# A change to a kernel

A Trainium2 kernel in raw Bass for eight cores. Each change is traced through the code before it is run; then its result is given, and at the end why.

## The inputs

From the reference program:

~~~python
D_MODEL = 1024
BATCH = 8
SEQ = 2048
DEPTH = 1
HEAD_DIM = 64
A_HEADS = 8
A_KV_HEADS = 2
B_HEADS = 8
B_KV_HEADS = 2
A_WIDTH = A_HEADS * HEAD_DIM
A_KV_WIDTH = A_KV_HEADS * HEAD_DIM
B_WIDTH = B_HEADS * HEAD_DIM
B_KV_WIDTH = B_KV_HEADS * HEAD_DIM
WINDOW = 128
BLOCK = 128
GRID_W = 64
ROPE_THETA = 10000.0
QK_EPS = 1e-6
LN_EPS = 1e-5
DN_ALPHA = (2.0 * DEPTH) ** 0.25
DN_BETA = (8.0 * DEPTH) ** -0.25
IN_SPLITS = (A_WIDTH, A_KV_WIDTH, A_KV_WIDTH, A_WIDTH,
             B_WIDTH, B_KV_WIDTH, B_KV_WIDTH, B_WIDTH,
             D_MODEL, D_MODEL)
IN_WIDTH = sum(IN_SPLITS)
IN_OFFSETS = tuple(int(v) for v in np.cumsum(IN_SPLITS)[:-1])
V_COLUMNS = (2, 6)
kernel_name = "hybrid_gated_window_axial_gqa_deepnorm"
def setup_inputs(seed: int = 0) -> dict:
    key = jax.random.key(seed)
    ks = jax.random.split(key, 12)
    x = jax.random.normal(ks[0], (BATCH, SEQ, D_MODEL), jnp.float32)
    col_scale = jnp.concatenate([
        jnp.full((w,), DN_BETA if i in V_COLUMNS else 1.0, jnp.float32)
        for i, w in enumerate(IN_SPLITS)])
    w_in = jax.random.normal(ks[1], (DEPTH, D_MODEL, IN_WIDTH), jnp.float32) * (D_MODEL ** -0.5) * col_scale
    b_gate = 0.02 * jax.random.normal(ks[2], (DEPTH, 2 * D_MODEL), jnp.float32)
    sink_a = 0.5 * jax.random.normal(ks[3], (DEPTH, A_HEADS), jnp.float32)
    qnorm_b = 1.0 + 0.02 * jax.random.normal(ks[4], (DEPTH, HEAD_DIM), jnp.float32)
    knorm_b = 1.0 + 0.02 * jax.random.normal(ks[5], (DEPTH, HEAD_DIM), jnp.float32)
    w_proj_a = jax.random.normal(ks[6], (DEPTH, A_WIDTH, D_MODEL), jnp.float32) * (A_WIDTH ** -0.5) * DN_BETA
    w_proj_b = jax.random.normal(ks[7], (DEPTH, B_WIDTH, D_MODEL), jnp.float32) * (B_WIDTH ** -0.5) * DN_BETA
    w_out = jax.random.normal(ks[8], (DEPTH, D_MODEL, D_MODEL), jnp.float32) * (D_MODEL ** -0.5) * DN_BETA
    ln_g = 1.0 + 0.02 * jax.random.normal(ks[9], (DEPTH, D_MODEL), jnp.float32)
    ln_b = 0.02 * jax.random.normal(ks[10], (DEPTH, D_MODEL), jnp.float32)
    return {"x": x, "w_in": w_in, "b_gate": b_gate, "sink_a": sink_a, "qnorm_b": qnorm_b,
            "knorm_b": knorm_b, "w_proj_a": w_proj_a, "w_proj_b": w_proj_b, "w_out": w_out,
            "ln_g": ln_g, "ln_b": ln_b}
~~~

## The kernel

This version passes the check below.

~~~python
import contextlib
import numpy as np
import concourse.bass as bass
import concourse.mybir as mybir
from concourse.bass_utils import run_bass_kernel_spmd
F32 = mybir.dt.float32
BF16 = mybir.dt.bfloat16
F32R = mybir.dt.float32r
AF = mybir.ActivationFunctionType
ALU = mybir.AluOpType
SEQ = 2048
DM = 1024
QK_EPS = 1e-6
LN_EPS = 1e-5
DN_ALPHA = 2.0 ** 0.25
ENGS = ("pe", "act", "dve", "pool", "sp")
DMA_POOL = {"sp": 12, "pool": 12, "act": 4}
class Op:
    __slots__ = ("idx", "eng", "fn", "dma", "deps", "signal", "cnt", "pos", "dsem", "dval")
    def __init__(self, idx, eng, fn, dma):
        self.idx = idx
        self.eng = eng
        self.fn = fn
        self.dma = dma
        self.deps = ()
        self.signal = False
        self.cnt = 0
        self.pos = 0
        self.dsem = None
        self.dval = 0
class Sched:
    def __init__(self, nc):
        self.nc = nc
        self.ops = []
        self.last_w = {}
        self.rd_eng = {}
        self.rd_dma = {}
    def op(self, eng, fn, reads=(), writes=(), dma=False):
        o = Op(len(self.ops), eng, fn, dma)
        deps = set()
        for r in reads:
            w = self.last_w.get(r)
            if w is not None:
                deps.add(w)
            if r[0] == "PS":
                deps.update(v for q, v in self.rd_eng.get(r, {}).items() if q != eng)
        for k in writes:
            w = self.last_w.get(k)
            if w is not None:
                deps.add(w)
            deps.update(self.rd_eng.get(k, {}).values())
            deps.update(self.rd_dma.get(k, ()))
        o.deps = tuple(sorted(deps))
        for r in reads:
            if dma:
                self.rd_dma.setdefault(r, []).append(o.idx)
            else:
                self.rd_eng.setdefault(r, {})[eng] = o.idx
        for k in writes:
            self.last_w[k] = o.idx
            self.rd_eng[k] = {}
            self.rd_dma[k] = []
        self.ops.append(o)
        return o
    def _need_sync(self, p, o):
        if p.eng == o.eng and not o.dma:
            if p.eng == "pe":
                return False
            if o.pos - p.pos > 8:
                return False
        return True
    def emit(self, es):
        nc = self.nc
        ops = self.ops
        streams = {e: [] for e in ENGS}
        for o in ops:
            o.pos = len(streams[o.eng])
            streams[o.eng].append(o)
        for o in ops:
            for d in o.deps:
                p = ops[d]
                if p.dma:
                    continue
                if self._need_sync(p, o):
                    p.signal = True
        for e in ENGS:
            c = 0
            for o in streams[e]:
                if o.dma:
                    continue
                if o.signal:
                    c += 1
                o.cnt = c
        esem = {e: es.enter_context(nc.semaphore(f"es_{e}")) for e in ("pe", "act", "dve", "pool")}
        dsems = {q: [es.enter_context(nc.semaphore(f"ds_{q}{i}")) for i in range(n)]
                 for q, n in DMA_POOL.items()}
        for q, n in DMA_POOL.items():
            k = 0
            for o in streams[q]:
                if o.dma:
                    o.dsem = (q, k % n)
                    o.dval = 16 * (k // n + 1)
                    k += 1
        def run_stream(e, engobj):
            waited = {}
            def wait(semkey, sem, val):
                if waited.get(semkey, 0) >= val:
                    return
                waited[semkey] = val
                engobj.wait_ge(sem, val)
            for o in streams[e]:
                for d in o.deps:
                    p = ops[d]
                    if p.dma:
                        wait(("d",) + p.dsem, dsems[p.dsem[0]][p.dsem[1]], p.dval)
                    elif self._need_sync(p, o):
                        wait(("e", p.eng), esem[p.eng], p.cnt)
                if o.dma:
                    sem = dsems[o.dsem[0]][o.dsem[1]]
                    if o.dval > 16:
                        wait(("d",) + o.dsem, sem, o.dval - 16)
                    o.fn(engobj).then_inc(sem, 16)
                else:
                    ins = o.fn(engobj)
                    if o.signal:
                        ins.then_inc(esem[e], 1)
            if e in DMA_POOL:
                last = {}
                for o in streams[e]:
                    if o.dma:
                        last[o.dsem] = o.dval
                for k, v in last.items():
                    wait(("d",) + k, dsems[k[0]][k[1]], v)
        block = es.enter_context(nc.Block())
        @block.sync
        def _(eng):
            run_stream("sp", eng)
        @block.tensor
        def _(eng):
            run_stream("pe", eng)
        @block.scalar
        def _(eng):
            run_stream("act", eng)
        @block.vector
        def _(eng):
            run_stream("dve", eng)
        @block.gpsimd
        def _(eng):
            run_stream("pool", eng)
def build_program():
    nc = bass.Bass("TRN2", target_bir_lowering=False)
    d_xT = nc.dram_tensor("xT", [4, 128, 4096], F32, kind="ExternalInput").ap()
    d_x = nc.dram_tensor("x", [SEQ, DM], F32, kind="ExternalInput").ap()
    d_ws = nc.dram_tensor("ws", [128, 8192], F32, kind="ExternalInput").ap()
    d_wg = nc.dram_tensor("wg", [7, 128, 4096], F32, kind="ExternalInput").ap()
    d_wpa = nc.dram_tensor("wpa", [128, 4096], F32, kind="ExternalInput").ap()
    d_wpb = nc.dram_tensor("wpb", [128, 4096], F32, kind="ExternalInput").ap()
    d_wo = nc.dram_tensor("wo", [128, 8192], F32, kind="ExternalInput").ap()
    d_cvec = nc.dram_tensor("cvec", [128, 20], F32, kind="ExternalInput").ap()
    d_gqk = nc.dram_tensor("gqk", [128, 128], F32, kind="ExternalInput").ap()
    d_lng = nc.dram_tensor("lng", [128, DM], F32, kind="ExternalInput").ap()
    d_lnb = nc.dram_tensor("lnb", [128, DM], F32, kind="ExternalInput").ap()
    d_cs = nc.dram_tensor("cs", [128, 1024], F32, kind="ExternalInput").ap()
    d_bias = nc.dram_tensor("biasA", [128, 8 * 384], F32, kind="ExternalInput").ap()
    d_ident = nc.dram_tensor("ident", [128, 128], F32, kind="ExternalInput").ap()
    d_out = nc.dram_tensor("out", [SEQ, DM], F32, kind="ExternalOutput").ap()
    with contextlib.ExitStack() as es:
        def sb(name, shape, dt):
            return es.enter_context(nc.sbuf_tensor(name, shape, dt))
        XT = sb("XT", [128, 4, 8, 512], BF16)
        SZR = sb("SZ", [128, 4096], F32)
        QB = sb("QB", [128, 4, 4, 512], BF16)
        KB = sb("KB", [128, SEQ], BF16)
        VX = sb("VX", [128, 16, 256], BF16)
        ONES = sb("ONES", [128, 32], BF16)
        WROT = sb("WROT", [128, 2, 8, 512], BF16)
        WR = sb("WR", [128, 8192], F32)
        PT = sb("PT", [128, 6, 2, 512], BF16)
        G = sb("G", [128, 5, 512], F32)
        O = sb("O", [128, 2, 512], F32)
        R = sb("R", [128, 2, 512], F32)
        TR = sb("TR", [128, 2, 256], F32)
        D = sb("D", [128, 2, 2, 8], F32)
        QA = sb("QA", [128, 2, 4, 512], BF16)
        KA = sb("KA", [128, SEQ], BF16)
        BIASC = sb("BIASC", [128, 8, 768], BF16)
        T = sb("T", [128, 4096], F32)
        LNG = sb("LNG", [128, DM], F32)
        LNB = sb("LNB", [128, DM], F32)
        CV = sb("CV", [128, 20], F32)
        CVH = sb("CVH", [128, 16], F32)
        ESINK = sb("ESINK", [128, 4], F32)
        IDENT = sb("IDENT", [128, 128], BF16)
        GQK = sb("GQK", [128, 128], F32)
        SS = sb("SS", [128, 2, 10], F32)
        RS = sb("RS", [128, 2, 10], F32)
        STT = sb("STT", [128, 2, 12], F32)
        MV = sb("MV", [128, 2, 2], F32)
        SM = sb("SM", [128, 2, 4], F32)
        NHALF = sb("NHALF", [128, 1], F32)
        SCR = sb("SCR", [128, 12], F32)
        PS = es.enter_context(nc.psum_tensor("PS", [128, 8, 512], F32))
        PSF = PS[:].rearrange("p b f -> p (b f)")
        WS = SZR[:].bitcast(BF16).rearrange("p (k c) -> p k c", k=8)
        SZ = SZR[:].bitcast(BF16).rearrange("p (n c t) -> p n c t", n=2, c=8)
        TAB = T[:, 0:4096].rearrange("p (a t d) -> p a t d", a=4, t=16)
        MT = T[:, 0:2048].bitcast(BF16).rearrange("p (c t) -> p c t", c=8)
        XB = [T[:, 2048 + 1024 * i:3072 + 1024 * i] for i in range(2)]
        QBF = QB[:].rearrange("p n c t -> p n (c t)").bitcast(F32)
        QAF = QA[:].rearrange("p n c t -> p n (c t)").bitcast(F32)
        XB += [QBF[:, i, :] for i in range(3)] + [QAF[:, i, :] for i in range(2)]
        WPA = WR[:, 0:2048].bitcast(BF16).rearrange("p (c o) -> p c o", c=4)
        WPB = WR[:, 2048:4096].bitcast(BF16).rearrange("p (c o) -> p c o", c=4)
        WO = WR[:, 4096:8192].bitcast(BF16).rearrange("p (c o) -> p c o", c=8)
        CS = WR[:, 0:1024].rearrange("p (a t d) -> p a t d", a=2, t=16)
        SQ = [WR[:, 1024 + 640 * i:1664 + 640 * i] for i in range(2)]
        RA = [WR[:, 2304 + 640 * i:2944 + 640 * i] for i in range(2)]
        RB = [WR[:, 3584 + 640 * i:4224 + 640 * i] for i in range(2)]
        RC = [WR[:, 4864 + 640 * i:5504 + 640 * i] for i in range(2)]
        QO = [WR[:, 6144 + 320 * i:6464 + 320 * i].bitcast(BF16) for i in range(2)]
        RG_SZ, RG_W, RG_T = ("RG", "SZ"), ("RG", "W"), ("RG", "T")
        RG_Q0, RG_Q1 = ("RG", "Q0"), ("RG", "Q1")
        RG_B = [("RG", "B", n) for n in range(4)]
        RG_B0, RG_B1, RG_B2 = RG_B[0:3]
        RG_Q = [RG_Q0, RG_Q1]
        s = Sched(nc)
        def pk(b, h=None):
            return [("PS", b, 0), ("PS", b, 1)] if h is None else [("PS", b, h)]
        def mm(out, lhsT, rhs, start, stop, reads, writes, skip=False):
            s.op("pe", lambda e: e.matmul(out, lhsT=lhsT, rhs=rhs, start=start, stop=stop, skip_group_check=skip),
                 reads=reads, writes=writes)
        def act(out, in_, func, reads, writes, bias=None, scale=None):
            kw = {}
            if bias is not None:
                kw["bias"] = bias
            if scale is not None:
                kw["scale"] = scale
            s.op("act", lambda e: e.activation(out=out, in_=in_, func=func, **kw), reads=reads, writes=writes)
        def tt(eng, out, in0, in1, op, reads, writes):
            s.op(eng, lambda e: e.tensor_tensor(out=out, in0=in0, in1=in1, op=op), reads=reads, writes=writes)
        def stt(out, in0, scalar, in1, op0, op1, reads, writes):
            s.op("dve", lambda e: e.scalar_tensor_tensor(out=out, in0=in0, scalar=scalar, in1=in1, op0=op0, op1=op1),
                 reads=reads, writes=writes)
        def dma(eng, out, in_, reads, writes):
            s.op(eng, lambda e: e.dma_start(out=out, in_=in_), reads=reads, writes=writes, dma=True)
        sw_n = [0]
        def switch(rg):
            k = sw_n[0]
            sw_n[0] += 1
            s.op("dve", lambda e: e.memset(SCR[:, k:k + 1], 0.0), writes=[rg])
        def load_ws(kc, after=()):
            dma("pool", WS[:, kc, :], d_ws[:, kc * 1024:(kc + 1) * 1024], [RG_SZ] + list(after), [("WS", kc)])
        def load_xt(n, k0, k1, after=()):
            dma("pool", XT[:, n, k0:k1, :], d_xT[n, :, k0 * 512:k1 * 512].rearrange("p (k t) -> p k t", t=512),
                list(after), [("XT", n, k) for k in range(k0, k1)])
        def wg_piece(g, slot, q):
            dma("pool", WROT[:, slot, 2 * q:2 * q + 2, :],
                d_wg[g, :, q * 1024:(q + 1) * 1024].rearrange("p (k c) -> p k c", c=512), [], [("W", slot, q)])
        bg = []
        def background(fn, tag=None):
            bg.append((tag, fn))
        slow = []
        def flush(tag):
            k = max([i for i, b_ in enumerate(bg) if b_[0] == tag], default=-1)
            for _ in range(k + 1):
                bg.pop(0)[1]()
        def load_wg(i):
            for q in range(4):
                background((lambda q: lambda: wg_piece(seq[i], i % 2, q))(q), ("WG", i))
        dma("sp", CV[:], d_cvec, [], [("CV",)])
        dma("sp", CS, d_cs.rearrange("p (a t d) -> p a t d", a=2, t=16), [RG_W], [("CS",)])
        dma("sp", GQK[:], d_gqk, [], [("GQK",)])
        load_ws(0)
        load_xt(0, 0, 2)
        load_ws(1)
        load_ws(2)
        load_xt(0, 2, 4)
        s.op("pool", lambda e: e.memset(ONES[:], 1.0), writes=[("ONES",)])
        s.op("pool", lambda e: e.memset(NHALF[:], -0.5), writes=[("NHALF",)])
        load_ws(3, [("WS", 0)])
        load_ws(4, [("WS", 0)])
        load_xt(0, 4, 6, [("WS", 1)])
        load_ws(5, [("WS", 2)])
        load_ws(6, [("XT", 0, 2)])
        load_xt(0, 6, 8, [("WS", 3)])
        load_ws(7, [("WS", 4)])
        dma("pool", IDENT[:], d_ident, [], [("IDENT",)])
        load_xt(1, 0, 4, [("WS", 5)])
        load_xt(1, 4, 8, [("WS", 6)])
        act(ESINK[:], CV[:, 16:20], AF.Exp, reads=[("CV",)], writes=[("ESINK",)])
        s.op("dve", lambda e: e.tensor_scalar_mul(out=CVH[:], in0=CV[:, 0:16], scalar1=0.5),
             reads=[("CV",)], writes=[("CVH",)])
        for qk in range(2):
            for hf in range(2):
                g_own = GQK[:, 64 * qk + 32 * hf:64 * qk + 32 * hf + 32].unsqueeze(1).to_broadcast([128, 16, 32])
                tt("dve", TAB[:, qk, :, 32 * hf:32 * hf + 32], CS[:, 0], g_own, ALU.mult,
                   [("GQK",), ("CS",), RG_T, RG_W], [("TAB", qk, hf)])
                stt(TAB[:, 2 + qk, :, 32 * hf:32 * hf + 32], CS[:, 1], 1.0 if hf == 0 else -1.0, g_own,
                    ALU.mult, ALU.mult, [("GQK",), ("CS",), RG_T, RG_W], [("TAB", 2 + qk, hf)])
        KTAB = [("TAB", a, h) for a in range(4) for h in range(2)]
        def s_part(t, kc, bk, part):
            n, tt_ = t // 4, t % 4
            xs = XT[:, n, kc, tt_ * 128:(tt_ + 1) * 128]
            rd = [("XT", n, kc), ("WS", kc), RG_SZ]
            if part == 0:
                mm(PS[:, bk, 0:512], xs, WS[:, kc, 0:512], kc == 0, kc == 7, rd, pk(bk))
            elif part == 1:
                mm(PS[:, bk + 1, 0:384], xs, WS[:, kc, 512:896], kc == 0, kc == 7, rd, pk(bk + 1))
            else:
                mm(PS[:, bk + 1, 384:512], WS[:, kc, 896:1024], xs, kc == 0, kc == 7, rd, pk(bk + 1))
        def s_mm(t, bk):
            for part in (1, 2, 0) if t > 3 else (1, 0):
                for kc in range(8):
                    s_part(t, kc, bk, part)
        def ka_first(kc):
            mm(PS[:, 4, :], WS[:, kc, 896:1024], XT[:, 0, kc, :], kc == 0, kc == 7,
               [("XT", 0, kc), ("WS", kc), RG_SZ], pk(4))
        def s_copy(t, bk):
            act(VX[:, t, :], PS[:, bk + 1, 128:384], AF.Copy, pk(bk + 1), [("V", t)])
            if t > 3:
                act(KA[:, t * 128:(t + 1) * 128], PS[:, bk + 1, 384:512], AF.Copy, pk(bk + 1), [("KA", t)])
        def s_rope(t, bk):
            i = t % 2
            pq = PSF[:, bk * 512:bk * 512 + 640]
            for qk, lo, nh in ((0, 0, 8), (1, 512, 2)):
                for a, dst, kd in ((0, RA[i], "RA"), (2, RB[i], "RB")):
                    tab = TAB[:, a + qk, t, :].unsqueeze(1).to_broadcast([128, nh, 64])
                    tt("dve", dst[:, lo:lo + nh * 64].rearrange("p (h d) -> p h d", d=64),
                       pq[:, lo:lo + nh * 64].rearrange("p (h d) -> p h d", d=64), tab, ALU.mult,
                       pk(bk + qk) + KTAB + [RG_W, RG_T], [(kd, i, qk)])
            act(SQ[i], pq, AF.Square, pk(bk) + pk(bk + 1) + [RG_W], [("SQ", i)], scale=0.125)
            ra = RA[i].rearrange("p (h s d) -> p h s d", s=2, d=32)
            rb = RB[i].rearrange("p (h s d) -> p h s d", s=2, d=32)
            rc = RC[i].rearrange("p (h s d) -> p h s d", s=2, d=32)
            for hf in range(2):
                tt("pool", rc[:, :, hf, :], ra[:, :, hf, :], rb[:, :, 1 - hf, :], ALU.add,
                   [("RA", i, 0), ("RA", i, 1), ("RB", i, 0), ("RB", i, 1), RG_W], [("RC", i, hf)])
        def s_stat(t):
            i = t % 2
            s.op("dve", lambda e: e.tensor_reduce(out=SS[:, i, :], in_=SQ[i].rearrange("p (h d) -> p h d", d=64),
                                                  axis=mybir.AxisListType.X, op=ALU.add),
                 reads=[("SQ", i), RG_W], writes=[("SS", i)])
            act(RS[:, i, :], SS[:, i, :], AF.Ln, [("SS", i)], [("RS", i)], bias=QK_EPS, scale=1.0)
            act(RS[:, i, :], RS[:, i, :], AF.Exp, [("RS", i)], [("RS", i)], scale=-0.5)
        def s_final(t):
            i = t % 2
            tt("dve", QO[i].rearrange("p (h d) -> p h d", d=64), RC[i].rearrange("p (h d) -> p h d", d=64),
               RS[:, i, :].unsqueeze(2).to_broadcast([128, 10, 64]), ALU.mult,
               [("RC", i, 0), ("RC", i, 1), ("RS", i), RG_W], [("QO", i)])
        def s_tr(t, bk):
            i = t % 2
            ptr = PSF[:, bk * 512:bk * 512 + 320].bitcast(BF16)
            for c in range(5):
                o_, i_ = ptr[:, c * 128:(c + 1) * 128], QO[i][:, c * 128:(c + 1) * 128]
                s.op("pe", (lambda o_, i_: lambda e: e.transpose(o_, i_, IDENT[:]))(o_, i_),
                     reads=[("QO", i), ("IDENT",), RG_W], writes=pk(bk))
            act(QB[:, t // 4, :, (t % 4) * 128:(t % 4 + 1) * 128], ptr[:, 0:512].rearrange("p (c t) -> p c t", c=4),
                AF.Copy, pk(bk) + [RG_B[t // 4]], [("QB", t)])
            act(KB[:, t * 128:(t + 1) * 128], ptr[:, 512:640], AF.Copy, pk(bk), [("KB", t)])
        dense_rr = [0]
        banks = [6, 7]
        def dense_bank():
            dense_rr[0] += 1
            return banks[(dense_rr[0] - 1) % len(banks)]
        fill = []
        done = set()
        final_done = set()
        cur = [None]
        def pump(n):
            k = 0
            while k < n:
                if cur[0] is None:
                    if not fill:
                        return k
                    bank = dense_bank()
                    tag, mms, fin = fill.pop(0)
                    if tag[0] == "PJ":
                        while any((4 * tag[1] + c_, tag[3]) not in final_done for c_ in range(4)):
                            tick()
                    cur[0] = [tag, mms, fin, bank, 0]
                tag, mms, fin, bank, i = cur[0]
                mms[i](bank)
                cur[0][4] += 1
                k += 1
                if cur[0][4] == len(mms):
                    cur[0] = None
                    done.add(tag)
                    if fin is not None:
                        fin(bank)
            return k
        def ensure(tags):
            while any(t_ not in done for t_ in tags):
                assert pump(1) == 1, tags
        def wx_mms(wv, wkeys, f0, n, rg):
            def one(kc):
                def go(bank):
                    mm(PS[:, bank, :], wv[:, kc, f0:f0 + 128], XT[:, n, kc, :], kc == 0, kc == 7,
                       [wkeys(kc), ("XT", n, kc)] + rg, pk(bank))
                return go
            return [one(kc) for kc in range(8)]
        def q_wrot(gi, f, n):
            mms = wx_mms(WROT[:, gi % 2], lambda kc: ("W", gi % 2, kc // 2), f * 128, n, [])
            def first(bank):
                flush(("WG", gi))
                first_mm(bank)
            first_mm = mms[0]
            mms[0] = first
            return mms
        def add_qa(slot, c, n, after=None):
            def fin(bank):
                s.op("dve", lambda e: e.tensor_copy(out=QA[:, n % 2, c, :], in_=PS[:, bank, :]),
                     reads=pk(bank) + [RG_Q[n % 2]], writes=[("QA", c, n % 2)])
                if after is not None:
                    after()
            fill.append((("QA", c, n), q_wrot(slot, c, n), fin))
        g_rr = [0]
        def next_g():
            g_rr[0] += 1
            return (g_rr[0] - 1) % 5
        def add_z(slot, m, c, n, after=None):
            ch = 4 * m + c
            def fin(bank):
                gi = next_g()
                act(G[:, gi, :], PS[:, bank, :], AF.Tanh, pk(bank), [("G", gi)], scale=0.5)
                stt(SZ[:, n % 2, ch, :], G[:, gi, :], 1.0, PS[:, bank, :], ALU.add, ALU.mult,
                    pk(bank) + [("G", gi), RG_SZ], [("SZ", ch, n % 2)])
                if after is not None:
                    after()
            fill.append((("Z", ch, n), q_wrot(slot, c, n), fin))
        def add_p3(slot, o, n, after=None):
            gs = {}
            def fin_gate(w):
                def fin(bank):
                    gs[w] = next_g()
                    act(G[:, gs[w], :], PS[:, bank, :], AF.Tanh, pk(bank) + [("CVH",)], [("G", gs[w])],
                        bias=CVH[:, 8 * w + o:8 * w + o + 1], scale=0.5)
                    if w == 1 and after is not None:
                        after()
                return fin
            def fin_proj(w):
                def fin(bank):
                    gi = gs[w]
                    stt(G[:, gi, :], G[:, gi, :], 1.0, PS[:, bank, :], ALU.add, ALU.mult, pk(bank) + [("G", gi)], [("G", gi)])
                    if w == 1:
                        tt("dve", MT[:, o, :], G[:, gs[0], :], G[:, gs[1], :], ALU.add,
                           [("G", gs[0]), ("G", gs[1]), RG_T], [("MT", o)])
                return fin
            def proj_mms(w):
                wv, kw = (WPA, "WPA") if w == 0 else (WPB, "WPB")
                def one(kc):
                    def go(bank):
                        mm(PS[:, bank, :], wv[:, kc, o * 128:(o + 1) * 128], SZ[:, n % 2, 4 * w + kc, :],
                           kc == 0, kc == 3, [(kw, kc), ("SZ", 4 * w + kc, n % 2), RG_W, RG_SZ], pk(bank))
                    return go
                return [one(kc) for kc in range(4)]
            return ([(("GT", w, o, n), q_wrot(slot, 2 * w + o % 2, n), fin_gate(w)) for w in range(2)],
                    [(("PJ", w, o, n), proj_mms(w), fin_proj(w)) for w in range(2)])
        now = [0]
        due = {}
        def later(k, fn):
            due.setdefault(now[0] + k, []).append(fn)
        def tick():
            now[0] += 1
            for fn in due.pop(now[0], []):
                fn()
            if bg:
                bg.pop(0)[1]()
            elif slow:
                slow.pop(0)()
        xb_keys = lambda i: [("XB", i, 0), ("XB", i, 1)]
        def xslot(t):
            return t % 3 if t < 9 else t - 6 if t < 12 else t - 12 if t < 15 else 6
        def xrg(t):
            return {2: RG_B0, 3: RG_B1, 4: RG_B2, 5: RG_Q0, 6: RG_Q1}.get(xslot(t), RG_T)
        x_next = {0: 3, 1: 4, 2: 5, 3: 6, 4: 7, 5: 8, 6: 12, 7: 13, 8: 14}
        def load_x(t):
            i = xslot(t)
            dma("sp", XB[i], d_x[t * 128:(t + 1) * 128, :], [xrg(t)], xb_keys(i))
        def add_wo(t):
            i, st, rg = xslot(t), t % 2, xrg(t)
            xb = XB[i]
            def mms(h):
                def one(kc):
                    def go(bank):
                        mm(PS[:, bank, :], MT[:, kc, (t % 4) * 128:(t % 4 + 1) * 128], WO[:, kc, h * 512:(h + 1) * 512],
                           kc == 0, kc == 7, [("MT", kc), ("WO", kc), RG_W, RG_T], pk(bank))
                    return go
                return [one(kc) for kc in range(8)]
            def fin(h):
                def go(bank):
                    xh = xb[:, h * 512:(h + 1) * 512]
                    stt(xh, xh, 4.0 * DN_ALPHA, PS[:, bank, :], ALU.mult, ALU.add,
                        pk(bank) + [("XB", i, h), rg], [("XB", i, h)])
                    s.op("dve", lambda e: e.bn_stats(out=STT[:, st, 6 * h:6 * h + 6], in_=xh),
                         reads=[("XB", i, h), rg], writes=[("STT", st, h)])
                    if h == 1:
                        stats()
                return go
            def stats():
                s.op("dve", lambda e: e.bn_aggr(out=MV[:, st, :], in_=STT[:, st, :]),
                     reads=[("STT", st, 0), ("STT", st, 1)], writes=[("MV", st)])
                s.op("dve", lambda e: e.tensor_scalar_add(out=SM[:, st, 0:1], in0=MV[:, st, 1:2], scalar1=16.0 * LN_EPS),
                     reads=[("MV", st)], writes=[("SM", st, 0)])
                tt("pool", SM[:, st, 1:2], SM[:, st, 0:1], NHALF[:], ALU.pow, [("SM", st, 0), ("NHALF",)], [("SM", st, 1)])
                if t in (12, 13, 15):
                    s.op("dve", lambda e: e.tensor_scalar(out=SM[:, st, 2:3], in0=MV[:, st, 0:1], scalar1=SM[:, st, 1:2],
                                                          scalar2=-1.0, op0=ALU.mult, op1=ALU.mult),
                         reads=[("MV", st), ("SM", st, 1)], writes=[("SM", st, 2)])
                if t < 12:
                    later(2, norm)
                elif t < 15:
                    later(1, norm)
                else:
                    norm()
            def part(lo, hi):
                ks = [("XB", i, h) for h in range(lo, hi)]
                return slice(512 * lo, 512 * hi), ks
            def gain(lo, hi):
                sl, ks = part(lo, hi)
                stt(xb[:, sl], xb[:, sl], MV[:, st, 0:1], LNG[:, sl], ALU.subtract, ALU.mult,
                    ks + [("MV", st), ("LNG",), rg], ks)
            def back(lo, hi):
                sl, ks = part(lo, hi)
                stt(xb[:, sl], xb[:, sl], SM[:, st, 1:2], LNB[:, sl], ALU.mult, ALU.add,
                    ks + [("SM", st, 1), ("LNB",), rg], ks)
            def scale(lo, hi):
                sl, ks = part(lo, hi)
                act(xb[:, sl], xb[:, sl], AF.Identity, ks + [("SM", st, 1), ("SM", st, 2), rg], ks,
                    bias=SM[:, st, 2:3], scale=SM[:, st, 1:2])
            def affine(eng, tab, key, op, lo, hi):
                sl, ks = part(lo, hi)
                tt(eng, xb[:, sl], xb[:, sl], tab[:, sl], op, ks + [key, rg], ks)
            def send(lo, hi):
                sl, ks = part(lo, hi)
                dma("sp", d_out[t * 128:(t + 1) * 128, sl], xb[:, sl], ks + [rg], [])
            def norm():
                if t in (12, 13):
                    scale(0, 2)
                    affine("pool", LNG, ("LNG",), ALU.mult, 0, 2)
                    later(4, shift)
                elif t < 15:
                    gain(0, 2)
                    later(1, store)
                else:
                    gain(0, 1)
                    scale(1, 2)
                    back(0, 1)
                    send(0, 1)
                    affine("dve", LNG, ("LNG",), ALU.mult, 1, 2)
                    affine("dve", LNB, ("LNB",), ALU.add, 1, 2)
                    send(1, 2)
            def shift():
                affine("dve", LNB, ("LNB",), ALU.add, 0, 2)
                send(0, 2)
            def store():
                back(0, 2)
                send(0, 2)
                if t in x_next:
                    later(6, lambda: load_x(x_next[t]))
            for h in range(2):
                fill.append((("WO", t, h), mms(h), fin(h)))
        biasv = d_bias.rearrange("p (h q) -> p h q", h=8)
        def load_bias():
            for r in range(2):
                dma("pool", BIASC[:, :, r * 384:(r + 1) * 384], biasv, [], [("BIAS", r)])
        def load_wp():
            for w_, d_, k_, n in ((WPA, d_wpa, "WPA", 4), (WPB, d_wpb, "WPB", 4), (WO, d_wo, "WO", 8)):
                for q in range(n):
                    slow.append((lambda w_, d_, k_, q: lambda: dma(
                        "pool", w_[:, q, :], d_[:, q * 1024:(q + 1) * 1024], [RG_W], [(k_, q)]))(w_, d_, k_, q))
        def s_post(p):
            if p < 16:
                s_rope(p, sbk[p])
            if 0 < p:
                s_final(p - 1)
            if p < 16:
                s_stat(p)
        seq = [0, 1, 2] + [0, 3, 4, 5, 6, 1, 2] * 2 + [3, 4, 5, 6] * 2
        seq_n = [0]
        def group():
            i = seq_n[0]
            seq_n[0] += 1
            def after():
                if i + 2 < len(seq):
                    load_wg(i + 2)
            return seq[i], i, after
        def add_qas(ns):
            g, slot, after = group()
            assert g == 0
            for n in ns:
                for c in range(4):
                    add_qa(slot, c, n, after if (n, c) == (ns[-1], 3) else None)
        def add_zs(m, ns):
            g, slot, after = group()
            assert g == 2 - m
            for n in ns:
                for c in range(4):
                    add_z(slot, m, c, n, after if (n, c) == (ns[-1], 3) else None)
        sbk = {t: 2 * ((t + 3) % 4) for t in range(16)}
        for kc in range(8):
            for t in range(3):
                s_part(t, kc, sbk[t], 1)
                s_part(t, kc, sbk[t], 0)
            ka_first(kc)
        s_copy(0, sbk[0])
        act(KA[:, 0:512], PS[:, 4, :], AF.Copy, pk(4), [("KA", t) for t in range(4)])
        s_copy(1, sbk[1])
        s_post(0)
        load_xt(2, 0, 8)
        s_copy(2, sbk[2])
        s_post(1)
        s_mm(3, sbk[3])
        s_copy(3, sbk[3])
        for t in range(4, 16):
            s_tr(t - 4, sbk[t - 4])
            s_mm(t, sbk[t])
            s_post(t - 2)
            s_copy(t, sbk[t])
            if t == 4:
                load_xt(3, 0, 8)
            if t == 7:
                load_wg(0)
                flush(("WG", 0))
            if t == 9:
                load_wg(1)
                flush(("WG", 1))
            if t == 11:
                load_bias()
        switch(RG_SZ)
        g_qa, g_zb = group(), group()
        for n in range(2):
            for c in range(4):
                add_qa(g_qa[1], c, n, g_qa[2] if (n, c) == (1, 3) else None)
            for c in range(4):
                add_z(g_zb[1], 1, c, n, g_zb[2] if (n, c) == (1, 3) else None)
        add_zs(0, [0, 1])
        XBK, YBK = 4, 5
        st_n = [0]
        it_n = [0]
        class Step:
            def __init__(self, it, kind, c, Q, idx, last):
                self.it, self.kind, self.c, self.Q, self.idx, self.last = it, kind, c, Q, idx, last
                k = st_n[0]
                st_n[0] += 1
                self.pair = 2 * (k % 2)
                self.slot = k % 6
                if kind == "B":
                    self.parts = [(idx, 0, 512)]
                else:
                    b = 4 * Q
                    ps = [[(b - 1, 0, 128), (b + 2, 128, 512)], [(b, 0, 256), (b + 3, 256, 512)],
                          [(b + 1, 0, 384), (b + 4, 384, 512)]][idx]
                    self.parts = [p_ for p_ in ps if 0 <= p_[0] < 16]
                self.lo, self.hi = self.parts[0][1], self.parts[-1][2]
            def scores(self):
                Q, c = self.Q, self.c
                for j, a, b in self.parts:
                    for h in range(2):
                        rows = slice(64 * h, 64 * h + 64)
                        js = slice(j * 128, (j + 1) * 128)
                        if self.kind == "B":
                            lh, rh = KB[rows, js], QB[rows, Q, c, a:b]
                            rd = [("KB", j), RG_B[Q]] + [("QB", t) for t in range(4 * Q, 4 * Q + 4)]
                        else:
                            lh, rh = KA[rows, js], QA[rows, Q % 2, c, a:b]
                            rd = [("KA", j), ("QA", c, Q % 2), RG_Q[Q % 2]]
                        mm(PS[:, self.pair + h, a:b], lh, rh, True, True, rd, pk(self.pair + h))
            def exp(self):
                lo, hi, p_ = self.lo, self.hi, self.pair
                pt = PT[:, self.slot, :, lo:hi]
                act(pt, PS[:, p_:p_ + 2, lo:hi], AF.Exp, pk(p_) + pk(p_ + 1), [("PT", self.slot)], scale=0.125)
            def bias(self):
                lo, hi = self.lo, self.hi
                pt = PT[:, self.slot, :, lo:hi]
                if self.kind == "A":
                    b0 = (2 - self.idx) * 128
                    tt("dve", pt, pt, BIASC[:, 2 * self.c:2 * self.c + 2, b0 + lo:b0 + hi], ALU.mult,
                       [("PT", self.slot), ("BIAS", 0), ("BIAS", 1)], [("PT", self.slot)])
            def pv(self):
                vb = 0 if self.kind == "A" else 128
                for n_, (j, a, b) in enumerate(self.parts):
                    for h in range(2):
                        rows = slice(64 * h, 64 * h + 64)
                        if self.kind == "B":
                            sta, sto = self.idx == 0, self.last
                        else:
                            sta, sto = self.idx == 0 and n_ == 0, True
                        mm(PS[rows, XBK, a:b], VX[:, j, vb + 64 * h:vb + 64 * h + 64], PT[:, self.slot, h, a:b], sta, sto,
                           [("V", j), ("PT", self.slot)], pk(XBK, h), skip=True)
            def ones(self):
                for h in range(2):
                    for f in range(2):
                        a, b = max(self.lo, 256 * f), min(self.hi, 256 * f + 256)
                        q = 2 * h + f
                        if a < b:
                            mm(PS[32 * q:32 * q + 32, YBK, a - 256 * f:b - 256 * f], ONES[:], PT[:, self.slot, h, a:b],
                               self.idx == 0, True, [("ONES",), ("PT", self.slot)], pk(YBK, h), skip=True)
        def epilogue(kind, c, Q):
            k = it_n[0] % 2
            it_n[0] += 1
            ch = (0 if kind == "A" else 4) + c
            ensure([("Z", ch, Q)])
            sz, zk = SZ[:, Q % 2, ch, :], ("SZ", ch, Q % 2)
            tt("dve", O[:, k, :], PS[:, XBK, :], sz, ALU.mult, pk(XBK) + [zk, RG_SZ], [("O", k)])
            def turn():
                s.op("dve", lambda e: e.transpose(out=TR[:, k, :], in_=PS[:, YBK, 0:256]), reads=pk(YBK), writes=[("TR", k)])
            def rec():
                d = TR[:, k, 0:256:32]
                if kind == "A":
                    s.op("dve", lambda e: e.tensor_scalar(out=d, in0=d, scalar1=ESINK[:, c:c + 1], scalar2=None, op0=ALU.add),
                         reads=[("TR", k), ("ESINK",)], writes=[("TR", k)])
                s.op("dve", lambda e: e.reciprocal(out=D[:, k, :, :], in_=d.unsqueeze(1).to_broadcast([128, 2, 8])),
                     reads=[("TR", k)], writes=[("D", k, q, f) for q in range(4) for f in range(2)])
                for q in range(4):
                    o, f = q ^ 1, 1 - q % 2
                    s.op("dve", (lambda q, f, o: lambda e: e.tensor_copy(
                        out=D[32 * q:32 * q + 32, k, f, :], in_=D[32 * o:32 * o + 32, k, f, :]))(q, f, o),
                        reads=[("D", k, o, f)], writes=[("D", k, q, f)])
                s.op("dve", lambda e: e.transpose(
                    out=R[:, k, :], in_=D[:, k, :, :].rearrange("p f c -> p (f c)").unsqueeze(2).to_broadcast([128, 16, 32])),
                    reads=[("D", k, q, f) for q in range(4) for f in range(2)], writes=[("R", k)])
            def final():
                tt("dve", sz, O[:, k, :], R[:, k, :], ALU.mult, [("O", k), ("R", k), RG_SZ], [zk])
                final_done.add((ch, Q))
            later(1, rec)
            later(2, final)
            return turn
        def make(its):
            steps = []
            for kind, c, Q in its:
                n = 16 if kind == "B" else 3
                for i in range(n):
                    steps.append(Step(None, kind, c, Q, i, i == n - 1))
            return steps
        def batches(steps):
            out, i = [], 0
            while i < len(steps):
                n = 1 if steps[i].kind == "A" else 2
                out.append(steps[i:i + n])
                i += n
            return out
        windows = [[("B", 0, 0), ("B", 1, 0), ("B", 2, 0), ("A", 0, 0), ("A", 1, 0), ("B", 3, 0), ("A", 2, 0), ("A", 3, 0)]]
        for Q in range(1, 4):
            windows.append([(kd, c, Q) for c in range(4) for kd in ("BA" if Q == 1 else "AB")])
        all_b = [(w, bt) for w, its in enumerate(windows) for bt in batches(make(its))]
        weights = [1.0 for _ in all_b]
        left_b = [sum(x for x, (w, _) in zip(weights, all_b) if w == k) for k in range(4)]
        def start_batch(bt):
            for st in bt:
                if st.kind == "A":
                    ensure([("QA", st.c, st.Q)])
            for st in bt:
                st.scores()
            for st in bt:
                st.exp()
        def p3_all(n, before=()):
            for g in range(4):
                gi, slot, after = group()
                assert gi == 3 + g
                g0, p0 = add_p3(slot, 2 * g, n)
                g1, p1 = add_p3(slot, 2 * g + 1, n, after)
                if g == 0 and before:
                    fill.extend(g0)
                    add_wo(before[0])
                    fill.extend(g1)
                    add_wo(before[1])
                    fill.extend(p0 + p1)
                else:
                    fill.extend(g0 + p0 + g1 + p1)
        def window_fill(w):
            n = w - 1
            switch(RG_B[w - 1])
            if w == 1:
                background(lambda: load_x(2))
            if w == 3:
                switch(RG_Q0)
                for t in range(9, 12):
                    background((lambda t: lambda: load_x(t))(t))
            if w < 3:
                add_qas([w + 1])
            p3_all(n, (4 * n - 2, 4 * n - 1) if n > 0 else ())
            if w < 3:
                k = len(fill)
                add_zs(1, [w + 1])
                add_zs(0, [w + 1])
                z = fill[k:]
                del fill[k:]
                fill.extend(z[0:3])
                add_wo(4 * n)
                fill.extend(z[3:6])
                add_wo(4 * n + 1)
                fill.extend(z[6:8])
            else:
                add_wo(4 * n)
                add_wo(4 * n + 1)
        def ln_loads():
            slow.append(lambda: dma("pool", LNG[:], d_lng, [], [("LNG",)]))
            slow.append(lambda: dma("pool", LNB[:], d_lnb, [], [("LNB",)]))
            for t in range(2):
                slow.append((lambda t: lambda: load_x(t))(t))
        def close_0():
            pump(8)
            whole()
            s_tr(13, dense_bank())
            s_final(14)
            s_stat(15)
        def close_1():
            whole()
            s_tr(14, dense_bank())
            s_final(15)
        def close_2():
            whole()
            s_tr(15, dense_bank())
            switch(RG_W)
            switch(RG_T)
            load_wp()
            ln_loads()
        def whole():
            while cur[0] is not None:
                pump(1)
        closing = [close_0, close_1, close_2]
        s_tr(12, sbk[12])
        s_rope(14, sbk[14])
        dense_rr[0] = 1
        pump(8)
        start_batch(all_b[0][1])
        s_final(13)
        s_stat(14)
        s_rope(15, sbk[15])
        started = 1
        carry = 0.0
        owed = []
        for i, (w, bt) in enumerate(all_b):
            if i < len(closing):
                closing[i]()
            while started < len(all_b) and sum(len(b_) for _, b_ in all_b[i + 1:started]) < 2:
                start_batch(all_b[started][1])
                started += 1
            for st in bt:
                st.pv()
            owed.extend(bt)
            if len(owed) == 4 or bt[-1].last:
                for st in owed:
                    st.ones()
                owed.clear()
            if bt[-1].last:
                turn = epilogue(bt[-1].kind, bt[-1].c, bt[-1].Q)
            for st in all_b[i + 1][1] if i + 1 < len(all_b) else ():
                st.bias()
            if bt[-1].last:
                turn()
            rem = sum(len(f[1]) for f in fill) + (len(cur[0][1]) - cur[0][4] if cur[0] is not None else 0)
            share = rem * weights[i] / left_b[w] + carry
            n_mm = int(share)
            carry = share - n_mm
            pump(n_mm)
            left_b[w] -= weights[i]
            tick()
            if i + 1 < len(all_b) and all_b[i + 1][0] != w:
                while slow:
                    slow.pop(0)()
                window_fill(w + 1)
        switch(RG_Q1)
        load_x(15)
        banks[:] = [6, 7, 0, 1, 2, 3, 4, 5]
        dense_rr[0] %= 2
        p3_all(3, (10, 11))
        for t in range(12, 16):
            add_wo(t)
        while pump(4):
            tick()
        for _ in range(14):
            tick()
        s.emit(es)
    return nc
def _pair_idx(base):
    idx = []
    for c in range(4):
        idx += list(range(base + 64 * c, base + 64 * c + 64))
        idx += list(range(base + 64 * (4 + c), base + 64 * (4 + c) + 64))
    return idx
def _cols(base, n):
    return list(range(base, base + n))
def _pack(w, cols):
    k = w.shape[0] // 128
    m = w[:, np.array(cols, dtype=np.int64)].reshape(k, 128, len(cols)).transpose(1, 0, 2)
    return np.ascontiguousarray(m.reshape(128, k * len(cols)))
def _const_tables():
    p = np.arange(128)
    tb = np.arange(16)
    freqs = 10000.0 ** (-np.arange(16, dtype=np.float64) / 16.0)
    row = 2.0 * tb[None, :] + (p // 64)[:, None]
    col = np.broadcast_to((p % 64)[:, None].astype(np.float64), (128, 16))
    ang = np.concatenate([row[:, :, None] * freqs, col[:, :, None] * freqs], axis=2)
    cs = np.stack([np.cos(ang), np.sin(ang)], axis=1)
    sk = np.arange(128)[:, None]
    qq = np.arange(384)[None, :]
    dist = np.abs(qq - 128 - sk).astype(np.float64)
    bias = np.zeros((128, 8, 384), np.float64)
    for c in range(4):
        for h2 in range(2):
            slope = 2.0 ** (-8.0 * (c + 4 * h2 + 1) / 8.0)
            bias[:, 2 * c + h2, :] = np.where(dist <= 128, np.exp(-slope * dist), 0.0)
    f32 = lambda a: np.ascontiguousarray(a, dtype=np.float32)
    return f32(cs.reshape(128, 1024)), f32(bias.reshape(128, 8 * 384)), f32(np.eye(128))
_CACHE = {}
def kernel(x, w_in, b_gate, sink_a, qnorm_b, knorm_b, w_proj_a, w_proj_b, w_out, ln_g, ln_b):
    x = np.asarray(x, dtype=np.float32)
    w = np.asarray(w_in, dtype=np.float32)[0]
    QA_, KA_, VA_, ZA_, QB_, KB_, VB_, ZB_, GA_, GB_ = 0, 512, 640, 768, 1280, 1792, 1920, 2048, 2560, 3584
    ws = _pack(w, _pair_idx(QB_) + _cols(KB_, 128) + _cols(VA_, 128) + _cols(VB_, 128) + _cols(KA_, 128))
    groups = [_pair_idx(QA_), _pair_idx(ZB_), _pair_idx(ZA_)]
    for g in range(4):
        groups.append(_cols(GA_ + 256 * g, 256) + _cols(GB_ + 256 * g, 256))
    wg = np.stack([_pack(w, g) for g in groups], axis=0)
    rows = np.array(_pair_idx(0), dtype=np.int64)
    every = _cols(0, DM)
    wpa = _pack(np.asarray(w_proj_a, np.float32)[0][rows], every)
    wpb = _pack(np.asarray(w_proj_b, np.float32)[0][rows], every)
    wo = _pack(np.asarray(w_out, np.float32)[0], every)
    cvec = np.zeros((128, 20), np.float32)
    cvec[:, 0:16] = np.asarray(b_gate, np.float32)[0].reshape(16, 128).T
    sk = np.asarray(sink_a, np.float32)[0]
    for c in range(4):
        cvec[:64, 16 + c] = sk[c]
        cvec[64:, 16 + c] = sk[4 + c]
    gqk = np.concatenate([np.asarray(qnorm_b, np.float32)[0], np.asarray(knorm_b, np.float32)[0]])
    gqk = np.ascontiguousarray(np.broadcast_to(gqk[None, :], (128, 128)))
    lng = np.ascontiguousarray(np.broadcast_to(np.asarray(ln_g, np.float32)[0][None, :], (128, DM)))
    lnb = np.ascontiguousarray(np.broadcast_to(np.asarray(ln_b, np.float32)[0][None, :], (128, DM)))
    cs, bias, ident = _const_tables()
    if "nc" not in _CACHE:
        _CACHE["nc"] = build_program()
    nc = _CACHE["nc"]
    shared = {"ws": ws, "wg": wg, "wpa": wpa, "wpb": wpb, "wo": wo, "cvec": cvec, "gqk": gqk, "lng": lng, "lnb": lnb,
              "cs": cs, "biasA": bias, "ident": ident}
    in_maps = []
    for b in range(8):
        m = dict(shared)
        m["xT"] = np.ascontiguousarray(x[b].T.reshape(8, 128, 4, 512).transpose(2, 1, 0, 3).reshape(4, 128, 4096))
        m["x"] = np.ascontiguousarray(x[b])
        in_maps.append(m)
    res = run_bass_kernel_spmd(nc, in_maps, core_ids=list(range(8)))
    return np.stack([np.asarray(r["out"], dtype=np.float32) for r in res.results], axis=0)
~~~

## The check

Each version is built for the chip and then run in the instruction-level simulator with its race detector on. The run must end, and the outputs must be finite and agree with the reference within bounds. A version can fail by a data race, a semaphore race, a deadlock, NaN or inf, wrong values, a read of memory that it has not written, or a refusal by the build. The simulator fills memory that was never written with NaN and refuses most reads of bytes that still belong to an earlier tile.

## Change 1, to the kernel above

~~~diff
--- before.py
+++ after.py
@@ -713,9 +713,10 @@
                      reads=[("TR", k)], writes=[("D", k, q, f) for q in range(4) for f in range(2)])
                 for q in range(4):
                     o, f = q ^ 1, 1 - q % 2
-                    s.op("dve", (lambda q, f, o: lambda e: e.tensor_copy(
+                    s.op("pool", (lambda q, f, o: lambda e: e.tensor_copy(
                         out=D[32 * q:32 * q + 32, k, f, :], in_=D[32 * o:32 * o + 32, k, f, :]))(q, f, o),
                         reads=[("D", k, o, f)], writes=[("D", k, q, f)])
+            def spread():
                 s.op("dve", lambda e: e.transpose(
                     out=R[:, k, :], in_=D[:, k, :, :].rearrange("p f c -> p (f c)").unsqueeze(2).to_broadcast([128, 16, 32])),
                     reads=[("D", k, q, f) for q in range(4) for f in range(2)], writes=[("R", k)])
@@ -723,7 +724,8 @@
                 tt("dve", sz, O[:, k, :], R[:, k, :], ALU.mult, [("O", k), ("R", k), RG_SZ], [zk])
                 final_done.add((ch, Q))
             later(1, rec)
-            later(2, final)
+            later(2, spread)
+            later(3, final)
             return turn
         def make(its):
             steps = []
~~~

### Trace

1. The diff, hunk by hunk.
- Hunk 1: the four `tensor_copy` on `D[32*q:32*q+32, k, f, :]` move from "dve" to "pool". Keys ("D",k,o,f) read, ("D",k,q,f) written. Semaphores `es_pool`, `es_dve`.
- Hunk 1, end: the transpose `D` to `R[:, k, :]` leaves `rec` and becomes `spread`, still on "dve".
- Hunk 2: `spread` at tick +2, `final` moves from +2 to +3. Touches ("R",k), ("O",k), ("SZ",ch,Q%2), `final_done`.

2. The copies by hand.
- q=0: o=1, f=1, writes partitions 0-31, reads 32-63.
- q=1: o=0, f=0, writes 32-63, reads 0-31.
- q=2: o=3, f=1, writes 64-95, reads 96-127.
- q=3: o=2, f=0, writes 96-127, reads 64-95.

Read keys are (1,1), (0,0), (3,1), (2,0). Written keys are (0,1), (1,0), (2,1), (3,0). The sets are disjoint, so no copy reads what another copy writes. The Trainium skill (GPSIMD Engine Reference) warns that consecutive Pool instructions do not order the cores; no copy depends on such an order.

3. Are the operands legal on Pool? `D` is SBUF, fp32, 32 partitions from 0, 32, 64 or 96, with 8 elements each. PSUM is not touched. Input and output start in different quadrants. The Trainium skill (GPSIMD Engine Reference) says core k works on partitions 16k to 16k+15 in ordinary compute, and that inter-core links move data across partitions. It does not say whether a `tensor_copy` with shifted start partitions is accepted. The builder's check is not printed, so this stays an open risk that no printed line settles.

4. Reciprocal to copies. The reciprocal declares `writes=[("D", k, q, f) ...]` for all eight keys. Each copy picks it up through `last_w`, and the engines differ, so `_need_sync` returns True. Pool waits on `es_dve` at the reciprocal's count, and the increment is attached by `ins.then_inc(esem[e], 1)`. Every byte a copy reads was written by that reciprocal.

5. Copies to `spread`. It reads all eight keys; four have a Pool copy as last writer, so DVE waits on `es_pool` up to the fourth copy's count. The next reciprocal on the same k depends on those copies through `last_w` and `rd_eng`.

6. Does k come round too early? k alternates per epilogue. The shortest iteration is kind A: 3 steps, batches of 1, one `tick()` each. With `now`=T at epilogue E0 (loop trip i):
- `rec` runs at the end of trip i.
- `spread` runs at the end of trip i+1.
- `final` runs at the end of trip i+2.

The next epilogue is at trip i+3 at the earliest, with the other k. The same k returns at i+6 at the earliest, as in ("A",0,0), ("A",1,0) followed by a B of 8 batches. `O`, `TR`, `D` and `R` of slot k are finished in program order well before. The extra ticks inside `pump` only bring the callbacks forward.

7. Readers of the final `SZ`. The PJ entries hold at `while any((4 * tag[1] + c_, tag[3]) not in final_done ...): tick()`. At the end of window 0, trip i ends with `rec`, then `window_fill(1)`. A PJ popped in trip i+1 ticks until `final` has run, now two ticks. After the last window the same loop guards `p3_all(3, ...)`, and the loop ends because `final` is already in `due`.

8. Writers of the same `SZ` slot. Z(ch, Q+2) overwrites slot Q%2. It is queued by `add_zs` after `p3_all(n)` in `fill`, which is popped in order. Every PJ for Q, and so every `final` for Q, precedes it.

9. Do extra ticks disturb the LayerNorm slots? For `t < 12`, `norm` is deferred 2 ticks, `store` 1 more, and `load_x`, where one follows, 6 more; added ticks only shorten these. In the tail, `pump(4)` ticks once per 4 matmuls, and `g0`, `add_wo(10)`, `g1` and `add_wo(11)` run before the first PJ, by which time `final` at +3 is done. The closing 14 ticks are unaffected.

10. Neighbours on Pool, and deadlock. The copies sit among `wg_piece` and `slow` DMA issues and the `pow` op. Every dependency points to a lower `idx`, and each stream is emitted in `idx` order, so no cycle can form. `es_pool` gains 32 epilogues × 4 = 128 increments, each in a fixed count. Same-engine pairs on DVE (`rec`, `spread`, `final`) keep the semaphore when within 8 positions, by the unchanged rule.

11. Weighing. No race, stale read or cycle follows from the printed lines. The riskiest new access is `spread` reading the Pool-written quadrants of `D`, closed by its `reads=[("D", k, q, f) ...]` and the cross-engine wait. The open point is step 3, a possible build refusal of the partition-shifted Pool copy. The forecast is a pass.

Verdict before the run: it passes the check (chance of passing: 77 in 100).

### Result

The version failed with a data race.

~~~text
RaceCondition: Serialization hazard (Pool instruction with Q7 core 0 reading SBUF partitions 32-47 then Pool instruction with Q7 core 2 reading SBUF partitions 32-47): the earlier instruction is Pool instruction #176 and engine Pool is only synchronized with Pool instructions through #172 when the current instruction issues; two Q7 cores both reading, or both writing, the same 16 SBUF partitions at the same time can corrupt data and hang the Pool engine (seen on trn2 hardware). Make the Pool engine wait for the earlier instruction's completion before it issues the current one.
Earlier instruction:
I-8884 :  PL TensorCopy out=[dt.float32@D_set+8:[[32, 32], [1, 8]]] in=[dt.float32@D_set+1032:[[32, 32], [1, 8]]]  update:S[es_pool]++1
Current instruction:
I-8892 :  PL TensorTensor out=[dt.float32@SM_set+5:[[8, 128], [1, 1]]] in=[dt.float32@SM_set+4:[[8, 128], [1, 1]], dt.float32@NHALF_set:[[1, 128], [1, 1]]] op=AluOpType.pow  update:S[es_pool]++1
~~~

## Trying a fix

#176 is the copy for q=0, k=0: offset 1032 is 32*32+8, so it reads partitions 32-63 at f=1. Cores are counted from the operand's start, so core 0 reads 32-47. The 128-partition `ALU.pow` in `stats` has core 2 read 32-47. Its keys SM and NHALF name no D, so nothing makes it wait for the copies; `s.op("pool", ...)` in `rec` set this off. Copies that follow a full-width Pool op, and the Pool `affine`, have the same gap. A repair that keeps both the copies and `pow` on Pool must order them in both directions. One key written by every Pool compute op does so at all these places. `_need_sync` must also keep that wait when DMA issues put the two ops more than 8 positions apart.

~~~diff
--- before.py
+++ after.py
@@ -39,4 +39,6 @@
         o = Op(len(self.ops), eng, fn, dma)
         deps = set()
+        if eng == "pool" and not dma:
+            writes = list(writes) + [("Q7",)]
         for r in reads:
             w = self.last_w.get(r)
@@ -67,5 +69,5 @@
             if p.eng == "pe":
                 return False
-            if o.pos - p.pos > 8:
+            if p.eng != "pool" and o.pos - p.pos > 8:
                 return False
         return True
~~~

Each Pool compute op now waits on `es_pool` for its predecessor's increment, so the copies, `pow`, the rope additions and `affine` cannot overlap across cores. Every new dependency points to an earlier op of the same stream, so no cycle arises; counts in `emit` are recomputed from the signals. No bytes or values change. The remaining risk is a second fault after the reported `pow`, such as in the delayed `spread` and `final`; their keys appear sufficient. A pass is likely. Chance of passing: 89 in 100.

The patched version passed the check.

The pass confirms that ordering Pool compute removes the report; it was not run on a chip. The patch cures the fault and keeps the copies on Pool, but adds more order than needed: the four copies, among which any given 16 partitions always fall to the same core, and the full-width operations among themselves now also wait. That gives up their overlap. Waits only between copies and full-width operations would be narrower. No run tested the `_need_sync` line alone. The try was wrong to count the Pool `affine` among the gaps: it waits for `scale` on ScalarE, which waits on `es_pool` for the `pow` of the same `t`, and every copy comes before that `pow` and is in its count. The gap lies between the copies and `pow`.

## Why change 1 failed

The rule comes from the message: two Q7 cores must not both read, or both write, the same 16 partitions at once, whatever the bytes. `Sched.op` orders by shared keys only. Before the change the copies ran on "dve", and every Pool compute operand spanned all 128 partitions from partition 0, so each core kept its own 16. The message reports corruption and hangs seen on trn2.

The trace in hindsight. Step 10 went wrong. It wrote "The copies sit among `wg_piece` and `slow` DMA issues and the `pow` op", then tested those neighbours for deadlock only, as if Pool instructions on different tensors needed no order.

Step 2 cited the warning that cores are not ordered, but closed with "no copy depends on such an order", comparing the four copies only with each other. Step 3 saw that input and output start in different quadrants and treated it only as a possible refusal; the build accepted it. Its map of core k to partitions 16k to 16k+15 does not hold for these copies, since it fits only operands that start at partition 0.

Step 11's "No race, stale read or cycle follows from the printed lines" rests on step 10 and falls with it; it named `spread` the riskiest access and never weighed a copy against `pow`. The patched version leaves `spread` as it was and orders the Pool neighbours.

Step 6's bound of i+6 holds, but its example does not reach it: ("A",0,0), ("A",1,0), then a B gives 3+8 = 11 trips. One case that does is ("B",2,0) to ("A",1,0).

To carry over. When an instruction moves to Pool, count the cores from the start partition of each operand, list the Pool compute instructions that precede or follow it, and check for a completion wait wherever another core reads, or writes, the same 16 partitions, even in a different tensor. A scheduler that orders by tensor keys emits no wait on this account.
